# A change to a kernel

A Trainium2 kernel in raw Bass. Each change is traced through the code before it is run; then its result is given, and at the end why.

## The inputs

From the reference program:

~~~python
D_MODEL = 1024
BATCH = 1
SEQ = 512
DEPTH = 2
DEC_BATCH = 8
DEC_SEQ = 1
PAST_LEN = 512
PAGE_SIZE = 128
N_A_LAYERS = DEPTH // 2
N_B_LAYERS = DEPTH - N_A_LAYERS
SSM_EXPAND = 2
SSM_WIDTH = SSM_EXPAND * D_MODEL
SSM_GROUP = 16
SSM_GROUPS = SSM_WIDTH // SSM_GROUP
SSM_STATE = 64
SSM_CHUNK = 128
DT_MIN = 0.001
DT_MAX = 0.1
HEAD_DIM = 64
N_HEADS = D_MODEL // HEAD_DIM
ATTN_WIDTH = N_HEADS * HEAD_DIM
DILATION_GROUPS = ((128, 1), (512, 4), (2048, 16))
N_GROUPS = len(DILATION_GROUPS)
MAX_WINDOW = max(w for w, _ in DILATION_GROUPS)
ALIBI_MAX_EXP = 8.0
RMS_EPS = 1e-6
NEG_INF = -1e30
kernel_name = 'yoco_s5_dilated_alibi_step'
~~~

The reference program's inputs, by name, type and shape:

~~~text
x_prompt: float32 [1, 512, 1024]
x_sample: float32 [8, 1, 1024]
state_s5_re: float32 [1, 8, 128, 64]
state_s5_im: float32 [1, 8, 128, 64]
cache_kv: float32 [8, 512, 2, 16, 64]
a_norm_pre: float32 [1, 1024]
a_w_in: float32 [1, 1024, 4096]
a_lam_re: float32 [1, 128, 64]
a_lam_im: float32 [1, 128, 64]
a_log_dt: float32 [1, 128]
a_b_re: float32 [1, 128, 64, 16]
a_b_im: float32 [1, 128, 64, 16]
a_c_re: float32 [1, 128, 16, 64]
a_c_im: float32 [1, 128, 16, 64]
a_d: float32 [1, 2048]
a_w_glu: float32 [1, 2048, 4096]
a_b_glu: float32 [1, 4096]
a_w_out: float32 [1, 2048, 1024]
a_norm_post: float32 [1, 1024]
kv_norm: float32 [1024]
w_kv: float32 [1024, 2048]
b_norm_pre: float32 [1, 1024]
b_w_in: float32 [1, 1024, 4096]
b_w_out: float32 [1, 1024, 1024]
b_norm_post: float32 [1, 1024]
~~~

## The kernel

This version passes the check below. Parts that the changes do not touch are left out, as marked.

~~~python
import math
from contextlib import ExitStack
import concourse.bass as bass
from concourse import mybir
F32 = mybir.dt.float32
F32R = mybir.dt.float32r
ALU = mybir.AluOpType
ACT = mybir.ActivationFunctionType
AX_X = mybir.AxisListType.X
P = 128
D = 1024
DT = D // P
W2 = 2048
WT = W2 // P
SEQ = 512
NS = 8
TOK = SEQ + NS
CUTS = ((0, 256), (256, TOK))
G = 128
NP = G // 2
CH = 16
ST = 64
L = 8
NC = SEQ // L
EPS = 1e-6
C_FIRST = NC + 1
C_LAST = C_FIRST + NS
YC = C_FIRST + NS
UC = C_LAST + NS
V_APRE, V_APOST, V_KV, V_BPRE, V_BPOST, V_D, V_BGLU = 0, 8, 16, 24, 32, 40, 56
NVEC = 88
# ... lines 32 to 38 left out
        self.end = nc.sbuf_usable_end
    def at(self, name, shape, offset, dtype=F32):
        size = 4
        for n in shape[1:]:
            size *= n
        size = (size + 31) // 32 * 32
        assert self.base + offset + size <= self.end, (name, offset, size, self.end - self.base)
        return self.nc.alloc_sbuf_tensor_at(name, shape, dtype, offset=self.base + offset), offset + size
class Dense:
    def __init__(self, nc, mem, name, units, first):
        def sem(x):
            return nc.alloc_semaphore(f"{name}_{x}")
        self.nc = nc
        self.mem = mem
# ... lines 53 to 66 left out
    def split_lo(self, pool, n, s):
        pool.wait_ge(self.hi_ready, n + 1)
        pool.tensor_tensor(self.mem.wl[s][:, :, :], self.mem.raw[s][:, :, :],
                           self.mem.wh[s][:, :, :].bitcast(F32), ALU.subtract).then_inc(self.lo_ready, 1)
    def start(self, pe):
        pe.sem_inc(self.unit_read, 2)
        for a in range(2):
            pe.sem_inc(self.acc_free[a], 1)
    def load_first(self, sp, before=None, total=0):
        for n in range(2):
            if before:
                sp.wait_ge(before.lo_ready, total + n + 1)
            sp.dma_start(self.mem.raw[n][:, :, :], self.first[n]).then_inc(self.landed[n], 16)
    def split_hi_first(self, act, before=None, total=0):
# ... lines 81 to 85 left out
    def split_lo_first(self, pool):
        pool.sem_inc(self.lo_ready, 2)
# ... lines 88 to 92 left out
        nc, mem = self.nc, self.mem
# ... lines 94 to 102 left out
    def first_tiles(self, pe, xh, xl, wait_block):
        nc, mem = self.nc, self.mem
        for a in range(2):
            pe.wait_ge(self.acc_free[a], 1)
        pe.wait_ge(self.lo_ready, 4)
        for k in range(8):
            wait_block(k)
            for a in range(2):
                for i, (w, x) in enumerate(((mem.wh, xh), (mem.wh, xl), (mem.wl, xh))):
                    for lo, hi in CUTS:
                        ins = nc.tensor.matmul(mem.acc[a][:, 256 + lo:256 + hi], w[a][:, k, :], x[:, k, lo:hi],
                                               start=k == 0 and i == 0, stop=k == 7 and i == 2)
                if k == 7:
                    ins.then_inc(self.unit_read, 1)
    def tile(self, pe, t, a, turn, xh, xl):
        pe.wait_ge(self.acc_free[a], turn + 1)
        for u in range(self.units):
            slot = u if self.units == 2 else a
            self.multiply(pe, self.units * t + u, slot, a, xh, xl, 8 * u, u == 0, u == self.units - 1)
# ... lines 122 to 127 left out
def paired(eng, start, end, body):
    if start % 2:
        body(start, 1, start // 2)
        start += 1
    if end - start >= 4:
        with eng.Fori(start // 2, end // 2) as h:
            body(2 * h, 0, h)
            body(2 * h + 1, 1, h)
    else:
        for i in range(start, end // 2 * 2):
            body(i, i % 2, i // 2)
    if end % 2:
        body(end - 1, 0, end // 2)
def plan(nc):
    mem = Memory(nc)
    o = 0
    mem.ident, o = mem.at("ident", [P, P], o)
    mem.ones, o = mem.at("ones", [P, P], o)
    mem.vec, o = mem.at("vec", [P, NVEC], o)
    mem.cst, o = mem.at("cst", [P, 8], o)
    o = 2048
    mem.xT, o = mem.at("xT", [P, DT, TOK], o)
    mem.acth_at = o
    mem.acth, o = mem.at("act_hi", [P, WT, TOK], o, F32R)
    mem.actl_at = o
    mem.actl, o = mem.at("act_lo", [P, WT, TOK], o, F32R)
    mem.ring_at = o
    mem.raw, mem.wh, mem.wl = [], [], []
# ... lines 156 to 163 left out
    mem.rest = o
    return mem
def setup(nc, mem, ten, dram):
    R = mem.rest
    mem.XH, o = mem.at("XH", [P, C_LAST, 2, NP], R)
    mem.Ct, o = mem.at("Ct", [P, 2, NP, CH], o)
    mem.apow, o = mem.at("apow", [P, L + 1, 2, NP], o)
    mem.p3_at = o
    mem.Bt, o = mem.at("Bt", [P, 2, NP, CH], o)
    mem.cb, o = mem.at("cb", [P, L, 2, NP], o)
    mem.Xs, o = mem.at("Xs", [P, NS, 2, NP], o)
    mem.Ksb, o = mem.at("Ksb", [P, G, CH], o)
# ... lines 176 to 193 stand in the diff
        def sem(x):
            return nc.alloc_semaphore(f"setup_{x}")
        x_in, v_in, c_in, h_in, l_in, b_in = (sem(x) for x in ("x_in", "vec_in", "c_in", "h0_in", "lam_in", "b_in"))
        masks = sem("masks")
# ... lines 198 to 204 stand in the diff
            xp = ten["x_prompt"][0, :, :].rearrange("(c j) d -> j c d", j=L)
# ... lines 206 to 212 stand in the diff
            at = 0
            for name in ("a_norm_pre", "a_norm_post", "kv_norm", "b_norm_pre", "b_norm_post", "a_d", "a_b_glu"):
                v = ten[name] if name == "kv_norm" else ten[name][0, :]
# ... lines 216 to 223 stand in the diff
            pool.memset(mem.ones[:, :], 1.0)
            pool.memset(mem.cst[:, :], EPS)
            pool.memset(mem.XH[:, 0, :, :], 0.0).then_inc(masks, 1)
# ... lines 227 to 245 stand in the diff
                if f >= 2:
                    pe.wait_ge(free, f - 1)
                for b in range(4):
                    nc.tensor.transpose(acc[f % 2][:, P * b:P * b + P], xtok[:, b, P * f:P * f + P], mem.ident[:, :])
                nc.tensor.transpose(acc[f % 2][:, SEQ:SEQ + NS], xsam[:, P * f:P * f + P],
                                    mem.ident[0:NS, 0:NS]).then_inc(full, 1)
            pe.wait_ge(v_in, 16 * 7)
            pe.wait_ge(rows, 1)
            pe.wait_ge(free, 7)
            nc.tensor.transpose(acc[0][:, 0:NVEC], vrow[:, :], mem.ident[0:NVEC, 0:NVEC])
# ... lines 256 to 283 stand in the diff
            def link(ins):
# ... lines 285 to 291 stand in the diff
                                lam[:, q, :].rearrange("c (e p) -> c e p", e=2), dtb, ALU.mult)
            v.tensor_copy(lrow[:, 2:4, :], lam[:, :, :]).then_inc(rows, 1)
            for f in range(DT):
                v.wait_ge(full, f + 1)
# ... lines 296 to 362 stand in the diff
            return nc.alloc_semaphore(f"{name}_{x}")
        self.nc, self.mem, self.name = nc, mem, name
        self.sq = []
        self.tmp = []
        for s in range(2):
            t, at = mem.at(f"{name}_sq{s}", [P, TOK], at)
# ... lines 369 to 372 left out
        self.root, at = mem.at(f"{name}_root", [P, TOK], at)
        self.rstd, at = mem.at(f"{name}_rstd", [P, TOK], at)
        self.end = at
        self.squared, self.summed = sem("squared"), sem("summed")
        self.rooted, self.rstd_ready = sem("rooted"), sem("rstd_ready")
        self.scaled, self.act_hi, self.act_lo = sem("scaled"), sem("act_hi"), sem("act_lo")
    def start(self, pe):
        pe.sem_inc(self.summed, 2)
    def square(self, act, f, q, x):
        act.wait_ge(self.summed, f + 1)
        act.activation(self.sq[q][:, :], x, ACT.Square).then_inc(self.squared, 1)
    def add(self, pe, f, q, first=False, last=False):
        pe.wait_ge(self.squared, f + 1)
        for h, (lo, hi) in enumerate(CUTS):
            ins = self.nc.tensor.matmul(self.mem.aux[h][:, 0:hi - lo], self.mem.ones[:, :],
                                        self.sq[q][:, lo:hi], start=first, stop=last)
        ins.then_inc(self.summed, 1)
    def take_root(self, act):
        act.wait_ge(self.summed, DT + 2)
        for h, (lo, hi) in enumerate(CUTS):
            ins = act.activation(self.root[:, lo:hi], self.mem.aux[h][:, 0:hi - lo], ACT.Sqrt,
                                 scale=1.0 / D, bias=self.mem.cst[:, 0:1])
        ins.then_inc(self.rooted, 1)
    def invert(self, v):
        v.wait_ge(self.rooted, 1)
        v.reciprocal(self.rstd[:, :], self.root[:, :]).then_inc(self.rstd_ready, 1)
        v.wait_ge(self.rstd_ready, 1)
    def apply(self, v, gains, first, n0=0):
        mem = self.mem
        def low(f):
            v.wait_ge(self.act_hi, n0 + f + 1)
            v.tensor_tensor(mem.actl[:, first + f, :], self.tmp[f % 2][:, :],
                            mem.acth[:, first + f, :].bitcast(F32), ALU.subtract).then_inc(self.act_lo, 1)
        for f in range(DT):
            if f >= 2:
                v.wait_ge(self.act_lo, n0 + f - 1)
# ... lines 409 to 413 left out
        v.wait_ge(self.act_lo, n0 + DT)
    def apply_tile(self, v, gains, first, f, n0):
        mem = self.mem
# ... lines 417 to 419 left out
        v.tensor_tensor(mem.actl[:, first + f, :], self.tmp[f % 2][:, :],
                        mem.acth[:, first + f, :].bitcast(F32), ALU.subtract).then_inc(self.act_lo, 1)
        v.wait_ge(self.act_lo, n0 + f + 1)
    def apply_tile_hi(self, act, first, f, n0):
        act.wait_ge(self.scaled, n0 + f + 1)
        act.activation(self.mem.acth[:, first + f, :], self.tmp[f % 2][:, :], ACT.Copy).then_inc(self.act_hi, 1)
    def apply_hi(self, act, first, n0=0):
        for f in range(DT):
            act.wait_ge(self.scaled, n0 + f + 1)
            act.activation(self.mem.acth[:, first + f, :], self.tmp[f % 2][:, :], ACT.Copy).then_inc(self.act_hi, 1)
NB = 8
BG = G // NB
BP = BG // 2
def states(nc, mem, ten, dram):
# ... lines 434 to 438 left out
    tab, o = mem.at("b_tab", [P, BP, 2, P], o)
    tabT, o = mem.at("b_tabT", [P, BP, 2, P], o)
    a = mem.acth_at + DT * TOK * 4
    cbd, a = mem.at("c_blockdiag", [P, BP, 2, 2, CH], a)
    ust = []
    for s in range(2):
        t, a = mem.at(f"u_out{s}", [P, TOK], a)
        ust.append(t)
# ... lines 447 to 452 stand in the diff
    su_s = su[:, SEQ:TOK].rearrange("(g i) s -> i g s", i=CH)
    with ExitStack() as ctx:
        def sem(x):
# ... lines 456 to 462 stand in the diff
        tab_ready, mul_done = sem("tab_ready"), sem("mul_done")
        tr_full, tr_free = sem("tr_full"), sem("tr_free")
        k_full, k_free = sem("k_full"), sem("k_free")
        x_full, x_free = sem("x_full"), sem("x_free")
        block = ctx.enter_context(nc.Block())
        @block.sync
        def _(sp):
# ... lines 470 to 472 left out
            def store_and_gather(b, s):
# ... lines 474 to 478 left out
                for j in range(L):
                    sp.dma_start(U[s][CH * j:CH * j + CH, :, 0:NC], su_p[j, :, cols(b, BG), :]).then_inc(U_in[s], 16)
                sp.dma_start(U[s][0:CH, :, C_FIRST:C_LAST], su_s[:, cols(b, BG), :]).then_inc(U_in[s], 16)
                sp.dma_start(U[s][P - CH:P, :, C_LAST:UC], su_s[:, cols(b, BG), :]).then_inc(U_in[s], 16)
            sp.sem_inc(u_stored, 32)
            sp.wait_ge(zeroed, 2)
            def batch(b, q, h):
                load(b)
                store_and_gather(b - 1, 1 - q)
            paired(sp, 1, NB, batch)
            nxt.load_first(sp, dn, WT)
            store_and_gather(NB - 1, 1)
        @block.gpsimd
        def _(pool):
            for s in range(2):
                pool.memset(U[s][:, :, :], 0.0).then_inc(zeroed, 1)
            pool.memset(cbd[:, :, :, :, :], 0.0).then_inc(zeroed, 1)
            paired(pool, 2, WT, lambda n, q, h: dn.split_lo(pool, n, q))
# ... lines 497 to 506 stand in the diff
                act.activation(ust[i][:, :], columns(mem.acc[i]), ACT.Copy).then_inc(u_copied, 1)
                act.wait_ge(u_copied, m + 1)
                act.sem_inc(dn.acc_free[i], 1)
            def copy_tab(b):
                for r in range(4):
                    act.wait_ge(tr_full, 4 * b + r + 1)
                    act.activation(tabT[:, 2 * r:2 * r + 2, :, :],
                                   aux[r % 2][:, :].rearrange("p (c z m) -> p c z m", c=2, z=2),
                                   ACT.Copy).then_inc(tr_free, 1)
            def batch(b, q, h):
                for i in range(2):
                    copy_u(2 * b - 2 + i, i, b - 1)
                    dn.split_hi(act, 2 * b + i, i, b)
                copy_tab(b - 1)
            paired(act, 1, NB, batch)
            for i in range(2):
                copy_u(WT - 2 + i, i, NB - 1)
            nxt.split_hi_first(act, dn, WT)
            copy_tab(NB - 1)
# ... lines 526 to 533 stand in the diff
            def build(b):
                def coef(z):
                    return mem.cb[:, :, z, cols(b, BP)].rearrange("p j c -> p c j").unsqueeze(3).broadcast_to([P, BP, L, CH])
                def inp(z):
                    return mem.Bt[:, z, cols(b, BP), :].unsqueeze(2).broadcast_to([P, BP, L, CH])
                for z in range(2):
# ... lines 540 to 543 left out
                    v.tensor_tensor(tab[:, :, z, :], t1[:, :, :, :].rearrange("p c j i -> p c (j i)"),
                                    t2[:, :, :, :].rearrange("p c j i -> p c (j i)"),
                                    ALU.subtract if z == 0 else ALU.add).then_inc(mul_done, 1)
# ... lines 547 to 552 left out
            def copy_k(b):
                v.wait_ge(k_full, b + 1)
                v.tensor_copy(mem.Ksb[:, cols(b, BG), :], aux[2][:, 0:BG * CH].rearrange("p (g o) -> p g o", o=CH)).then_inc(k_free, 1)
# ... lines 556 to 566 left out
            def batch(b, q, h):
                build(b)
                copy_x(b - 1)
                copy_k(b)
            paired(v, 1, NB, batch)
# ... lines 572 to 585 stand in the diff
                    pe.wait_ge(tr_free, 4 * b + r + 1)
                    for c in range(2):
                        for z in range(2):
                            ins = nc.tensor.transpose(aux[r % 2][:, 256 * c + P * z:256 * c + P * z + P],
                                                      tab[:, 2 * r + c, z, :], mem.ident[:, :])
# ... lines 591 to 597 left out
            def inputs(b, s, turn):
                pe.wait_ge(U_in[s], 160 * turn + 160)
                pe.wait_ge(tr_free, 4 * b + 6)
                pe.wait_ge(k_free, b + 1)
                for r in range(4):
                    pe.wait_ge(x_free, 4 * b + r + 1)
                    for c in range(2 * r, 2 * r + 2):
                        for z in range(2):
                            for e in range(2):
                                at = UC * (2 * (c % 2) + z)
                                ins = nc.tensor.matmul(aux[2 + r % 2][64 * e:64 * e + 64, at:at + UC],
# ... lines 609 to 623 stand in the diff
    zst = []
    for s in range(2):
        t, o = mem.at(f"z_out{s}", [P, TOK], o)
        zst.append(t)
    a8i, o = mem.at("a8_im_signed", [P, 2, NP], o)
    m1, o = mem.at("scan_m1", [P, 2, NP], o)
    m2, o = mem.at("scan_m2", [P, 2, NP], o)
# ... lines 631 to 635 left out
    aux = mem.aux
    w = blocks(ten["a_w_in"][0, :, :])
    kk = dram["k"].rearrange("i g (t o) -> i g t o", o=CH)
    with ExitStack() as ctx:
        def sem(x):
            return nc.alloc_semaphore(f"scan_{x}")
        dn = mem.z_proj
# ... lines 643 to 648 left out
        def _(sp):
            for s in range(2):
                sp.sem_inc(z_stored[s], 16)
            for j in range(L):
                sp.dma_start(kk[:, :, 14 - j, :], mem.Ksb[CH * j:CH * j + CH, :, :]).then_inc(k_stored, 16)
            sp.wait_ge(zeroed, 1)
            for t in range(7):
                sp.dma_start(kk[:, :, t, :], zer[0:CH, :, :, :].rearrange("p z c o -> p (z c) o")).then_inc(k_stored, 16)
# ... lines 657 to 659 left out
            def tile(m, i, h):
                dn.load(sp, m, i, w[:, :, bass.ds(W2 + m * P, P)])
                store(m - 2, i)
# ... lines 663 to 674 left out
        def _(pool):
            pool.memset(zer[0:CH, :, :, :], 0.0).then_inc(zeroed, 1)
            paired(pool, 2, WT, lambda n, q, h: dn.split_lo(pool, n, q))
        @block.scalar
        def _(act):
            def silu(m, i, h):
# ... lines 681 to 684 left out
                act.sem_inc(dn.acc_free[i], 1)
            def tile(m, i, h):
                silu(m - 2, i, h - 1)
                dn.split_hi(act, m, i, h)
# ... lines 689 to 692 left out
        def _(v):
            a8 = mem.apow[:, L, 0, :].unsqueeze(1).broadcast_to([P, 2, NP])
            v.tensor_scalar(a8i[:, 0, :], mem.apow[:, L, 1, :], -1.0, None, ALU.mult)
            v.tensor_copy(a8i[:, 1, :], mem.apow[:, L, 1, :]).then_inc(step, 1)
            v.wait_ge(step, 1)
            with v.Fori(0, NC // 4) as h:
                for q in range(4):
# ... lines 700 to 706 left out
                    v.tensor_tensor(m1[:, :, :], m1[:, :, :], m2[:, :, :], ALU.add).then_inc(step, 1)
                    v.wait_ge(step, 3 * c + 3)
                    v.tensor_tensor(now, now, m1[:, :, :], ALU.add).then_inc(step, 1)
                    v.wait_ge(step, 3 * c + 4)
            count = [0]
            def link(ins):
                count[0] += 1
                ins.then_inc(fin, 1)
                v.wait_ge(fin, count[0])
            hr = mem.XH[:, C_FIRST:C_LAST, 0, :]
            hi = mem.XH[:, C_FIRST:C_LAST, 1, :]
            ar = mem.apow[:, 1, 0, :].unsqueeze(1).broadcast_to([P, NS, NP])
            ai = mem.apow[:, 1, 1, :].unsqueeze(1).broadcast_to([P, NS, NP])
# ... lines 720 to 725 left out
            v.sem_inc(ended, 1)
            rows = srow[:, :, :, :].rearrange("p z s m -> p (z s) m")
            for r in range(5):
                n = min(4, 18 - 4 * r)
                v.wait_ge(s_full, r + 1)
                v.tensor_copy(rows[:, 4 * r:4 * r + n, :],
                              aux[r % 4][0:NP, 0:P * n].rearrange("p (s m) -> p s m", m=P)).then_inc(s_free, 1)
        @block.tensor
        def _(pe):
            dn.start(pe)
            paired(pe, 0, WT, lambda m, a, h: dn.tile(pe, m, a, h, mem.acth, mem.actl))
# ... lines 737 to 744 left out
def outputs(nc, mem, ten, dram):
# ... lines 746 to 759 left out
    mem.glu = nxt = Dense(nc, mem, "glu", 2, [w_glu[:, 8 * n:8 * n + 8, W2:W2 + P] for n in range(2)])
    assert o <= mem.rest
    aux = mem.aux
# ... lines 763 to 767 left out
    with ExitStack() as ctx:
        def sem(x):
            return nc.alloc_semaphore(f"outputs_{x}")
# ... lines 771 to 780 left out
        def _(sp):
            for s in range(2):
                sp.sem_inc(y_stored[s], 16)
            sp.wait_ge(zeroed, 4)
            def load(b, s):
                sp.wait_ge(y_full, 2 * b + 2)
                for j in range(L):
                    sp.dma_start(T[s][CH * j:CH * j + CH, :, :], kk[:, cols(b, BG), CH * (7 - j):CH * (15 - j)]).then_inc(T_in[s], 16)
                    sp.dma_start(U[s][CH * j:CH * j + CH, :, 0:NC], su_p[j, :, cols(b, BG), :]).then_inc(U_in[s], 16)
                sp.dma_start(U[s][0:CH, :, C_FIRST:C_LAST], su_s[:, cols(b, BG), :]).then_inc(U_in[s], 16)
# ... lines 791 to 799 left out
            def batch(b, q, h):
                load(b, q)
                fetch(b - 2, q, h - 1)
            paired(sp, 2, NB, batch)
            sp.wait_ge(mul, 6 * NB + 1)
# ... lines 805 to 814 left out
        def _(pe):
            pe.sem_inc(y_full, 4)
            def batch(b, s, turn):
# ... lines 818 to 834 left out
        def _(act):
# ... lines 836 to 844 left out
            def store_y(b, s):
                act.wait_ge(y_copied, 4 * b + 8)
                for j in range(L):
                    act.dma_start(sy_p[j, :, cols(b, BG), :], Y[s][CH * j:CH * j + CH, :, 0:NC]).then_inc(y_stored[s], 16)
                act.dma_start(sy_s[:, cols(b, BG), :], Y[s][0:CH, :, C_FIRST:C_LAST]).then_inc(y_stored[s], 16)
            def gelu(m, i):
# ... lines 851 to 853 left out
                act.activation(mem.acth[:, bass.ds(m, 1), :].rearrange("p o n -> p (o n)"), yt[i][:, :], ACT.Copy).then_inc(hi_r, 1)
# ... lines 855 to 858 left out
            def batch(b, q, h):
                for i in range(2):
                    gelu(2 * b - 4 + i, i)
                copy_y(b, q, h)
                store_y(b, q)
# ... lines 864 to 869 left out
        def _(v):
# ... lines 871 to 874 left out
            def build(b, s):
# ... lines 876 to 892 left out
                for r in range(2):
                    v.wait_ge(y_full, 2 * b + r + 3)
                    pairs = bass.ds(b * BP + BP // 2 * r, BP // 2)
# ... lines 896 to 912 left out
            def batch(b, q, h):
                build(b, q)
                for i in range(2):
                    add_skip(2 * b - 4 + i, i, b - 2)
                for i in range(2):
                    low(2 * b - 4 + i, i)
# ... lines 919 to 924 left out
def glu(nc, mem, ten, dram):
    o = mem.rest
    mem.yh, o = mem.at("y_hi", [P, WT, TOK], o, F32R)
    mem.yl, o = mem.at("y_lo", [P, WT, TOK], o, F32R)
    mem.glu_end = o
# ... lines 930 to 935 left out
    with ExitStack() as ctx:
        def sem(x):
            return nc.alloc_semaphore(f"gate_{x}")
        dn = mem.glu
        w_out = blocks(ten["a_w_out"][0, :, :])
        mem.a_out = nxt = Dense(nc, mem, "a_out", 2, [w_out[:, 8 * n:8 * n + 8, 0:P] for n in range(2)])
# ... lines 942 to 947 left out
            def tile(i, s, h, have=0):
                for a in range(have, 2):
                    for u in range(2):
                        at = bass.ds((i + WT) * P - a * W2, P)
                        dn.load(sp, 4 * i + 2 * a + u, u, w[:, 8 * u:8 * u + 8, at])
                sp.wait_ge(prod, i + 1)
                sp.dma_start(zt[s][:, :], dram["z"][cols(i), :]).then_inc(z_in[s], 16)
# ... lines 955 to 963 left out
        def _(pe):
            dn.start(pe)
            paired(pe, 0, 2 * WT, lambda m, a, h: dn.tile(pe, m, a, h, mem.acth, mem.actl))
# ... lines 967 to 971 left out
            def tile(i, s, h, first=False):
                if not first:
                    dn.split_hi(act, 4 * i, 0, 2 * i)
                    dn.split_hi(act, 4 * i + 1, 1, 2 * i)
                    high(i - 1, 1 - s)
                dn.split_hi(act, 4 * i + 2, 0, 2 * i + 1)
                dn.wait_tile(act, 2 * i)
                act.wait_ge(gated, i)
                act.activation(sg[s][:, :], columns(mem.acc[0]), ACT.Sigmoid,
                               bias=mem.vec[:, bass.ds(V_BGLU + WT + i, 1)]).then_inc(dn.acc_free[0], 1)
                dn.split_hi(act, 4 * i + 3, 1, 2 * i + 1)
# ... lines 983 to 1005 left out
def residual(nc, mem, name, dn, ten_w, units, xh, xl, gains, o_at, norm_at, natural=False, next_norm=None, nxt=None):
    ot, o = mem.at(f"{name}_o", [P, DT, TOK], o_at)
    w = blocks(ten_w)
    with ExitStack() as ctx:
        def sem(x):
            return nc.alloc_semaphore(f"{name}_{x}")
        nm = Norm(nc, mem, name + "_post", norm_at)
# ... lines 1013 to 1016 left out
            def tile(m, a, h):
                for u in range(units):
                    s = u if units == 2 else a
                    dn.load(sp, units * m + u, s, w[:, 8 * u:8 * u + 8, cols(m)])
# ... lines 1021 to 1029 left out
        def _(act):
            def square(m, q, h):
                act.wait_ge(dn.acc_free[q], h + 2)
                nm.square(act, m, q, ot[:, bass.ds(m, 1), :].rearrange("p o n -> p (o n)"))
            def tile(m, a, h, first=False):
                if units == 2:
                    dn.split_hi(act, 2 * m, 0, m)
                else:
                    dn.split_hi(act, m, a, h)
                if not first:
                    square(m - 2, a, h - 1)
                if units == 2:
                    dn.split_hi(act, 2 * m + 1, 1, m)
# ... lines 1043 to 1059 left out
            def tile(m, a, h):
                dn.tile(pe, m, a, h, xh, xl)
                nm.add(pe, m - 1, 1 - a)
# ... lines 1063 to 1074 left out
            def tile(m, a, h):
                dn.wait_tile(v, m)
                x = ot[:, bass.ds(m, 1), :].rearrange("p o n -> p (o n)")
                if natural:
                    v.tensor_copy(x[:, 0:SEQ].rearrange("p (j c) -> p j c", j=L),
                                  columns(mem.acc[a])[:, 0:SEQ].rearrange("p (c j) -> p j c", j=L))
                    v.tensor_copy(x[:, SEQ:TOK], columns(mem.acc[a])[:, SEQ:TOK]).then_inc(dn.acc_free[a], 1)
                else:
                    v.tensor_copy(x, columns(mem.acc[a])).then_inc(dn.acc_free[a], 1)
# ... lines 1084 to 1094 left out
    mem.kv_norm = Norm(nc, mem, "norm_kv", mem.glu_end + 6 * TOK * 4)
    wk = blocks(ten["w_kv"])
    mem.proj = Dense(nc, mem, "proj", 1, [wk[:, :, cols(n)] for n in range(2)])
    residual(nc, mem, "a_out", mem.a_out, ten["a_w_out"][0, :, :], 2, mem.yh, mem.yl, V_APOST, mem.acth_at, mem.glu_end,
             next_norm=mem.kv_norm, nxt=mem.proj)
def project(nc, mem, ten, dram):
    o = mem.rest
    mem.kv, o = mem.at("kvT", [P, 2 * DT, TOK], o)
    mem.v_at = mem.rest + DT * TOK * 4
    mem.q_at = o
    mem.q, o = mem.at("qT", [P, 3 * DT, TOK], o)
    mem.zb, o = mem.at("zb", [P, DT, TOK], o)
    mem.stat_at = o
# ... lines 1108 to 1113 left out
    with ExitStack() as ctx:
        def sem(x):
            return nc.alloc_semaphore(f"proj_{x}")
        dn = mem.proj
        nm = mem.kv_norm
# ... lines 1119 to 1127 left out
        def _(pe):
            dn.start(pe)
            dn.first_tiles(pe, mem.acth[:, 0:DT, :], mem.actl[:, 0:DT, :], lambda k: pe.wait_ge(nm.act_lo, k + 1))
            paired(pe, 2, 2 * DT, lambda m, a, h: dn.tile(pe, m, a, h, mem.acth[:, 0:DT, :], mem.actl[:, 0:DT, :]))
            pe.wait_ge(nm.act_lo, 2 * DT)
            paired(pe, 2 * DT, 6 * DT, lambda m, a, h: dn.tile(pe, m, a, h, mem.acth[:, DT:, :], mem.actl[:, DT:, :]))
# ... lines 1134 to 1169 left out
def token_rows(nc, mem, ten, dram):
    o = mem.acth_at
    mem.vnat, o = mem.at("v_block", [P, 4, D], o)
    mem.vres, o = mem.at("v_residue", [P, 4, D], o)
    mem.attn_at = o
# ... lines 1175 to 1178 left out
    acc = mem.acc
    with ExitStack() as ctx:
        def sem(x):
            return nc.alloc_semaphore(f"rows_{x}")
        full, moved_a, moved_v, stored = sem("full"), sem("moved_act"), sem("moved_dve"), sem("stored")
# ... lines 1184 to 1244 left out
def attention(nc, mem, ten, dram):
# ... lines 1246 to 1258 left out
    mem.o_nat, _ = mem.at("o_nat", [P, 4, D], mem.v_at)
# ... lines 1260 to 1265 left out
    aux, acc = mem.aux, mem.acc
    const = ten["constants"]
    with ExitStack() as ctx:
        def sem(x):
            return nc.alloc_semaphore(f"attn_{x}")
        c_in = sem("constants_in")
# ... lines 1272 to 1274 left out
        dve = sem("dve_chain")
# ... lines 1276 to 1350 left out
        def _(v):
            count = [0]
            def link(ins):
                count[0] += 1
                ins.then_inc(dve, 1)
                v.wait_ge(dve, count[0])
# ... lines 1357 to 1446 left out
def decode_attention(nc, mem, ten, dram):
# ... lines 1448 to 1457 left out
    at = mem.q_at
    for s in range(NV):
        t, at = mem.at(f"v_rows{s}", [P, 2, D], at)
        vring.append(t)
    qhi, _ = mem.at("q_new_hi", [NS, 3, D], at, F32R)
# ... lines 1463 to 1477 left out
    mem.od, _ = mem.at("d_out", [P, DT, NS], mem.stat_at)
    acc, aux = mem.acc, mem.aux
    spans = ((0, P + 1, 1), (P + 1, P + 1, 1), (2 * (P + 1), 33, 4))
    with ExitStack() as ctx:
        def sem(x):
            return nc.alloc_semaphore(f"decode_{x}")
        c_in, zeroed = sem("constants_in"), sem("zeroed")
# ... lines 1485 to 1491 left out
        dve = sem("dve_chain")
# ... lines 1493 to 1582 left out
        def _(v):
            count = [0]
            def link(ins):
                count[0] += 1
                ins.then_inc(dve, 1)
                v.wait_ge(dve, count[0])
# ... lines 1589 to 1644 left out
def gate_output(nc, mem, ten, dram):
# ... lines 1646 to 1650 left out
    aux = mem.aux
    w_out = blocks(ten["b_w_out"][0, :, :])
    mem.b_out = nxt = Dense(nc, mem, "b_out", 1, [w_out[:, :, cols(n)] for n in range(2)])
    with ExitStack() as ctx:
        def sem(x):
            return nc.alloc_semaphore(f"gate_o_{x}")
        full, prod, hi, lo = sem("transposed"), sem("product"), sem("hi_ready"), sem("lo_ready")
# ... lines 1658 to 1695 left out
def write_y(nc, mem, ten, dram):
    yo, o = mem.at("y_rows", [P, 4, D], mem.acth_at)
    ys, o = mem.at("y_sample_rows", [NS, D], o)
    acc = mem.acc
    with ExitStack() as ctx:
        def sem(x):
            return nc.alloc_semaphore(f"write_{x}")
        full, moved_a, moved_v, stored = sem("transposed"), sem("moved_act"), sem("moved_dve"), sem("stored")
# ... lines 1704 to 1746 left out
def trunk(nc, ten, phases=99):
    mem = plan(nc)
# ... lines 1749 to 1755 left out
    with ExitStack() as ctx:
        mem.acc = [ctx.enter_context(nc.psum_tensor(f"acc{a}", [P, 1024], F32)) for a in range(2)]
        mem.aux = [ctx.enter_context(nc.psum_tensor(f"aux{a}", [P, 512], F32)) for a in range(4)]
        mem.cache_moved = nc.alloc_semaphore("cache_moved")
        parts = (setup, states, gate_and_scan, outputs, glu, ssm_out,
# ... lines 1761 to 1785 left out
    arrays, ten = {}, {}
# ... lines 1787 to 1789 left out
        ten[name] = nc.dram_tensor(name, a.shape, mybir.dt.from_np(a.dtype), kind="ExternalInput").ap()
# ... lines 1791 to 1793 left out
        ten[name] = nc.dram_tensor(name, shape, F32, kind="ExternalOutput").ap()
# ... lines 1795 to 1797 left out
~~~

## The check

Each version is built for the chip and then run in the instruction-level simulator with its race detector on. The run must end, and the outputs must be finite and agree with the reference within bounds. A version can fail by a data race, a semaphore race, a deadlock, NaN or inf, wrong values, a read of memory that it has not written, or a refusal by the build. The simulator fills memory that was never written with NaN and refuses most reads of bytes that still belong to an earlier tile. The race detector takes semaphore waits and drains, with what follows from them, as order. Queue order serves between TensorE's matmuls and transposes, except in the row-tile case below; on another engine it does not order a compute instruction's write after an earlier compute instruction's read, whatever the distance. It also counts as data races, when nothing orders them, two engines on one PSUM bank and 32-partition quadrant, reads included; two matmuls from different row tiles of one tiling mode into one bank and quadrant; and two Pool instructions in which different Q7 cores both read or both write the same 16 partitions, the cores being counted from each operand's start partition. A wait on an engine's compute instruction covers its earlier compute instructions. Most reads of SBUF or PSUM bytes last written under another tensor's name are refused, padding included.

## Change 1, to the kernel above

~~~diff
--- before.py
+++ after.py
@@ -176,18 +176,18 @@
     mem.p1_at = o
     a = mem.acth_at
     xtok, a = mem.at("xtok", [P, SEQ // P, D], a)
-    xsam, a = mem.at("xsam", [NS, D], a)
-    crow, a = mem.at("crow", [P, 2, 8, P], a)
+    crow, a = mem.at("crow", [P, 2, 8, P], mem.acth_at + DT * TOK * 4)
     h0row, a = mem.at("h0row", [NP, 2, NS, P], a)
-    vrow, a = mem.at("vrow", [NVEC, P], a)
+    assert a <= mem.actl_at
+    mem.norm_a = nm = Norm(nc, mem, "norm_a", mem.actl_at + DT * TOK * 4)
+    xsam, a = mem.at("xsam", [NS, D], nm.end)
+    vrow, a = mem.at("vrow", [NVEC, P], mem.p1_at)
     lam, a = mem.at("lam", [NP, 2, P], a)
     ldt, a = mem.at("ldt", [NP, 2], a)
     dtr, a = mem.at("dtr", [NP, 2], a)
     lrow, a = mem.at("lrow", [NP, 4, P], a)
-    ls, a = mem.at("ls", [P, 4, NP], a)
-    w, a = mem.at("disc", [P, 16, NP], a)
-    tm, a = mem.at("powtmp", [P, 4, 4, NP], a)
-    acc = mem.acc
+    mem.ls, _ = mem.at("ls", [P, 4, NP], mem.p1_at + 4 * (2 * BG * UC + 2 * BP * 2 * P))
+    acc, aux = mem.acc, mem.aux
     w_in = blocks(ten["a_w_in"][0, :, :])
     mem.u_proj = dn = Dense(nc, mem, "u_proj", 1, [w_in[:, :, cols(n)] for n in range(2)])
     with ExitStack() as ctx:
@@ -198,7 +198,7 @@
         full, free = sem("transposed"), sem("moved")
         rows = sem("rows")
         dve = sem("dve_chain")
-        a_in, a_out = sem("act_ask"), sem("act_done")
+        dt_ready = sem("dt_ready")
         block = ctx.enter_context(nc.Block())
         @block.sync
         def _(sp):
@@ -206,7 +206,6 @@
             for j in range(L):
                 sp.dma_start(xtok[64 * (j % 2):64 * (j % 2) + 64, j // 2, :], xp[j]).then_inc(x_in, 16)
             sp.dma_start(xsam[:, :], ten["x_sample"][:, 0, :]).then_inc(x_in, 16)
-            dn.load_first(sp)
             for ri, name in enumerate(("a_lam_re", "a_lam_im")):
                 sp.dma_start(lam[:, ri, :], ten[name][0, :, :].rearrange("(c e) p -> c (e p)", e=2)).then_inc(l_in, 16)
             sp.dma_start(ldt[:, :], ten["a_log_dt"][0, :].rearrange("(c e) -> c e", e=2)).then_inc(l_in, 16)
@@ -216,8 +215,19 @@
                 n = v.shape[0] // P
                 sp.dma_start(vrow[at:at + n, :], v.rearrange("(f p) -> f p", p=P)).then_inc(v_in, 16)
                 at += n
+            dn.load_first(sp)
+            for ri, name in enumerate(("a_c_re", "a_c_im")):
+                c = ten[name][0, :, :, :].rearrange("(c e) o p -> e c o p", e=2)
+                for t in range(8):
+                    for e in range(2):
+                        sp.dma_start(crow[:, ri, t, 64 * e:64 * e + 64], c[e, 8 * t:8 * t + 8, :, :]).then_inc(c_in, 16)
             for ri, name in enumerate(("state_s5_re", "state_s5_im")):
                 sp.dma_start(h0row[:, ri, :, :], ten[name][0, :, :, :].rearrange("s (c e) p -> c s (e p)", e=2)).then_inc(h_in, 16)
+            for ri, name in enumerate(("a_b_re", "a_b_im")):
+                b = ten[name][0, :, :, :].rearrange("(c e) p i -> e p c i", e=2)
+                for e in range(2):
+                    sp.dma_start(mem.Bt[64 * e:64 * e + 64, ri, :, :], b[e]).then_inc(b_in, 16)
+            sp.wait_ge(b_in, 64)
         @block.gpsimd
         def _(pool):
             pool.memset(mem.ident[:, :], 0.0).then_inc(masks, 1)
@@ -227,19 +237,11 @@
             pool.wait_ge(masks, 2)
             pool.affine_select(out=mem.ident[:, :], in_=mem.ident[:, :], compare_op=ALU.not_equal, fill=1.0,
                                base=0, pattern=[[-1, P]], channel_multiplier=1).then_inc(masks, 1)
-            for ri, name in enumerate(("a_c_re", "a_c_im")):
-                c = ten[name][0, :, :, :].rearrange("(c e) o p -> e c o p", e=2)
-                for t in range(8):
-                    for e in range(2):
-                        pool.dma_start(crow[:, ri, t, 64 * e:64 * e + 64], c[e, 8 * t:8 * t + 8, :, :]).then_inc(c_in, 16)
-            for ri, name in enumerate(("a_b_re", "a_b_im")):
-                b = ten[name][0, :, :, :].rearrange("(c e) p i -> e p c i", e=2)
-                for e in range(2):
-                    pool.dma_start(mem.Bt[64 * e:64 * e + 64, ri, :, :], b[e]).then_inc(b_in, 16)
             dn.split_lo_first(pool)
-            pool.wait_ge(b_in, 64)
         @block.tensor
         def _(pe):
+            dn.start(pe)
+            nm.start(pe)
             pe.wait_ge(masks, 3)
             pe.wait_ge(x_in, 16 * 9)
             for f in range(DT):
@@ -256,28 +258,34 @@
             for q in range(4):
                 ins = nc.tensor.transpose(acc[0][:, 512 + NP * q:512 + NP * q + NP], lrow[:, q, :], mem.ident[0:NP, 0:NP])
             ins.then_inc(full, 1)
+            for f in range(DT):
+                nm.add(pe, f, f % 2, f == 0, f == DT - 1)
+            pe.wait_ge(free, 9)
+            dn.first_tiles(pe, mem.acth, mem.actl, lambda k: pe.wait_ge(nm.act_lo, k + 1))
             pe.wait_ge(c_in, 16 * 32)
-            for ri in range(2):
-                pe.wait_ge(free, 8 + ri)
-                for t in range(8):
-                    ins = nc.tensor.transpose(acc[1 - ri][:, P * t:P * t + P], crow[:, ri, t, :], mem.ident[:, :])
+            for r in range(4):
+                if r >= 2:
+                    pe.wait_ge(free, 8 + r)
+                for t in range(4):
+                    ins = nc.tensor.transpose(aux[2 + r % 2][:, P * t:P * t + P], crow[:, r // 2, 4 * (r % 2) + t, :],
+                                              mem.ident[:, :])
                 ins.then_inc(full, 1)
             pe.wait_ge(h_in, 32)
-            pe.wait_ge(free, 10)
             for ri in range(2):
+                pe.wait_ge(free, 12 + ri)
                 for s in range(NS):
-                    q = ri * NS + s
-                    ins = nc.tensor.transpose(acc[1][:, NP * q:NP * q + NP], h0row[:, ri, s, :], mem.ident[0:NP, 0:NP])
-            ins.then_inc(full, 1)
+                    ins = nc.tensor.transpose(aux[2 + ri][:, NP * s:NP * s + NP], h0row[:, ri, s, :], mem.ident[0:NP, 0:NP])
+                ins.then_inc(full, 1)
         @block.scalar
         def _(act):
+            act.wait_ge(l_in, 48)
+            act.activation(dtr[:, :], ldt[:, :], ACT.Exp).then_inc(dt_ready, 1)
+            for f in range(DT):
+                act.wait_ge(free, f + 1)
+                nm.square(act, f, f % 2, mem.xT[:, f, :])
+            nm.take_root(act)
             dn.split_hi_first(act)
-            act.wait_ge(l_in, 48)
-            act.activation(dtr[:, :], ldt[:, :], ACT.Exp).then_inc(a_out, 1)
-            act.wait_ge(a_in, 1)
-            act.activation(w[:, 0, :], ls[:, 0, :], ACT.Exp).then_inc(a_out, 1)
-            act.wait_ge(a_in, 2)
-            act.activation(w[:, 5:7, :], w[:, 3:5, :], ACT.Sin).then_inc(a_out, 1)
+            nm.apply_hi(act, 0)
         @block.vector
         def _(v):
             count = [0]
@@ -285,7 +293,7 @@
                 count[0] += 1
                 ins.then_inc(dve, 1)
                 v.wait_ge(dve, count[0])
-            v.wait_ge(a_out, 1)
+            v.wait_ge(dt_ready, 1)
             dtb = dtr[:, :].unsqueeze(2).broadcast_to([NP, 2, ST])
             for q in range(2):
                 v.tensor_tensor(lrow[:, q, :].rearrange("c (e p) -> c e p", e=2),
@@ -296,67 +304,17 @@
                 v.tensor_copy(mem.xT[:, f, :], acc[f % 2][:, 0:TOK]).then_inc(free, 1)
             v.wait_ge(full, 9)
             v.tensor_copy(mem.vec[:, :], acc[0][:, 0:NVEC])
-            link(v.tensor_copy(ls[:, :, :], acc[0][:, 512:768].rearrange("p (q c) -> p q c", q=4)))
+            link(v.tensor_copy(mem.ls[:, :, :], acc[0][:, 512:768].rearrange("p (q c) -> p q c", q=4)))
             v.sem_inc(free, 1)
-            v.sem_inc(a_in, 1)
+            nm.invert(v)
+            nm.apply(v, V_APRE, 0)
+            for r in range(4):
+                v.wait_ge(full, 10 + r)
+                pairs = slice(NP // 2 * (r % 2), NP // 2 * (r % 2) + NP // 2)
+                v.tensor_copy(mem.Ct[:, r // 2, pairs, :], aux[2 + r % 2][:, :].rearrange("p (c o) -> p c o", o=CH)).then_inc(free, 1)
             for ri in range(2):
-                v.wait_ge(full, 10 + ri)
-                v.tensor_copy(mem.Ct[:, ri, :, :], acc[1 - ri][:, :].rearrange("p (c o) -> p c o", o=CH)).then_inc(free, 1)
-            v.wait_ge(full, 12)
-            for ri in range(2):
-                v.tensor_copy(mem.XH[:, C_FIRST:C_LAST, ri, :],
-                              acc[1][:, 512 * ri:512 * ri + 512].rearrange("p (s c) -> p s c", s=NS))
-            magic = 1.5 * 2.0 ** 23
-            parts = (6.28125, 0.0019340515136718750, 2 * math.pi - 6.28125 - 0.0019340515136718750)
-            link(v.tensor_scalar(w[:, 1, :], ls[:, 1, :], 1.0 / (2 * math.pi), magic, ALU.mult, ALU.add))
-            link(v.tensor_scalar(w[:, 1, :], w[:, 1, :], -magic, None, ALU.add))
-            link(v.scalar_tensor_tensor(w[:, 2, :], w[:, 1, :], -parts[0], ls[:, 1, :], ALU.mult, ALU.add))
-            link(v.scalar_tensor_tensor(w[:, 2, :], w[:, 1, :], -parts[1], w[:, 2, :], ALU.mult, ALU.add))
-            link(v.scalar_tensor_tensor(w[:, 2, :], w[:, 1, :], -parts[2], w[:, 2, :], ALU.mult, ALU.add))
-            top = 3.1415925
-            link(v.tensor_scalar(w[:, 3, :], w[:, 2, :], top, -top, ALU.min, ALU.max))
-            link(v.tensor_scalar(w[:, 7, :], w[:, 3, :], -1.0, None, ALU.mult))
-            link(v.tensor_tensor(w[:, 7, :], w[:, 7, :], w[:, 3, :], ALU.max))
-            link(v.tensor_scalar(w[:, 4, :], w[:, 7, :], -1.0, math.pi / 2, ALU.mult, ALU.add))
-            v.sem_inc(a_in, 1)
-            v.memset(mem.apow[:, 0, 0, :], 1.0)
-            link(v.memset(mem.apow[:, 0, 1, :], 0.0))
-            v.wait_ge(a_out, 3)
-            v.tensor_tensor(mem.apow[:, 1, 0, :], w[:, 0, :], w[:, 6, :], ALU.mult)
-            link(v.tensor_tensor(mem.apow[:, 1, 1, :], w[:, 0, :], w[:, 5, :], ALU.mult))
-            nr, ar, ai, lr, li = w[:, 8, :], mem.apow[:, 1, 0, :], mem.apow[:, 1, 1, :], ls[:, 2, :], ls[:, 3, :]
-            v.tensor_scalar(nr, ar, -1.0, None, ALU.add)
-            v.tensor_tensor(w[:, 9, :], lr, lr, ALU.mult)
-            link(v.tensor_tensor(w[:, 10, :], li, li, ALU.mult))
-            link(v.tensor_tensor(w[:, 9, :], w[:, 9, :], w[:, 10, :], ALU.add))
-            v.reciprocal(w[:, 11, :], w[:, 9, :])
-            v.tensor_tensor(w[:, 12, :], nr, lr, ALU.mult)
-            v.tensor_tensor(w[:, 13, :], ai, li, ALU.mult)
-            v.tensor_tensor(w[:, 14, :], ai, lr, ALU.mult)
-            link(v.tensor_tensor(w[:, 15, :], nr, li, ALU.mult))
-            v.tensor_tensor(w[:, 12, :], w[:, 12, :], w[:, 13, :], ALU.add)
-            link(v.tensor_tensor(w[:, 14, :], w[:, 14, :], w[:, 15, :], ALU.subtract))
-            cr, ci = w[:, 1, :], w[:, 2, :]
-            v.tensor_tensor(cr, w[:, 12, :], w[:, 11, :], ALU.mult)
-            link(v.tensor_tensor(ci, w[:, 14, :], w[:, 11, :], ALU.mult))
-            for n in (1, 2, 4):
-                ar, ai = mem.apow[:, 1:n + 1, 0, :], mem.apow[:, 1:n + 1, 1, :]
-                br = mem.apow[:, n, 0, :].unsqueeze(1).broadcast_to([P, n, NP])
-                bi = mem.apow[:, n, 1, :].unsqueeze(1).broadcast_to([P, n, NP])
-                v.tensor_tensor(tm[:, 0, 0:n, :], ar, br, ALU.mult)
-                v.tensor_tensor(tm[:, 1, 0:n, :], ai, bi, ALU.mult)
-                v.tensor_tensor(tm[:, 2, 0:n, :], ar, bi, ALU.mult)
-                link(v.tensor_tensor(tm[:, 3, 0:n, :], ai, br, ALU.mult))
-                v.tensor_tensor(mem.apow[:, n + 1:2 * n + 1, 0, :], tm[:, 0, 0:n, :], tm[:, 1, 0:n, :], ALU.subtract)
-                link(v.tensor_tensor(mem.apow[:, n + 1:2 * n + 1, 1, :], tm[:, 2, 0:n, :], tm[:, 3, 0:n, :], ALU.add))
-            for j in range(L):
-                ar, ai = mem.apow[:, L - 1 - j, 0, :], mem.apow[:, L - 1 - j, 1, :]
-                v.tensor_tensor(tm[:, 0, 0, :], ar, cr, ALU.mult)
-                v.tensor_tensor(tm[:, 1, 0, :], ai, ci, ALU.mult)
-                v.tensor_tensor(tm[:, 2, 0, :], ar, ci, ALU.mult)
-                link(v.tensor_tensor(tm[:, 3, 0, :], ai, cr, ALU.mult))
-                v.tensor_tensor(mem.cb[:, j, 0, :], tm[:, 0, 0, :], tm[:, 1, 0, :], ALU.subtract)
-                link(v.tensor_tensor(mem.cb[:, j, 1, :], tm[:, 2, 0, :], tm[:, 3, 0, :], ALU.add))
+                v.wait_ge(full, 14 + ri)
+                v.tensor_copy(mem.XH[:, C_FIRST:C_LAST, ri, :], aux[2 + ri][:, :].rearrange("p (s c) -> p s c", s=NS))
 class Norm:
     def __init__(self, nc, mem, name, at):
         def sem(x):
@@ -447,6 +405,9 @@
     t1, a = mem.at("tab_t1", [P, BP, L, CH], a)
     t2, a = mem.at("tab_t2", [P, BP, L, CH], a)
     assert a <= mem.actl_at
+    tm, _ = mem.at("powtmp", [P, 4, 4, NP], a - 2 * BP * L * CH * 4)
+    dw, _ = mem.at("disc", [P, 16, NP], mem.norm_a.end)
+    ls = mem.ls
     aux = mem.aux
     su, w = dram["u"], blocks(ten["a_w_in"][0, :, :])
     su_p = su[:, 0:SEQ].rearrange("(g i) (j c) -> j i g c", i=CH, j=L)
@@ -456,7 +417,7 @@
             return nc.alloc_semaphore(f"states_{x}")
         dn = mem.u_proj
         mem.z_proj = nxt = Dense(nc, mem, "z_proj", 1, [w[:, :, W2 + P * n:W2 + P * n + P] for n in range(2)])
-        nm = Norm(nc, mem, "norm_a", mem.actl_at + DT * TOK * 4)
+        dve, a_in, a_out = sem("dve_chain"), sem("act_ask"), sem("act_done")
         zeroed = sem("zeroed")
         u_copied, u_stored = sem("u_copied"), sem("u_stored")
         U_in = [sem("U_in0"), sem("U_in1")]
@@ -497,10 +458,9 @@
             nxt.split_lo_first(pool)
         @block.scalar
         def _(act):
-            for f in range(DT):
-                nm.square(act, f, f % 2, mem.xT[:, f, :])
-            nm.take_root(act)
-            nm.apply_hi(act, 0)
+            act.activation(dw[:, 0, :], ls[:, 0, :], ACT.Exp).then_inc(a_out, 1)
+            act.wait_ge(a_in, 1)
+            act.activation(dw[:, 5:7, :], dw[:, 3:5, :], ACT.Sin).then_inc(a_out, 1)
             def copy_u(m, i, b):
                 dn.wait_tile(act, m)
                 act.wait_ge(u_stored, 32 * b + 32)
@@ -526,8 +486,62 @@
         @block.vector
         def _(v):
             v.sem_inc(mul_done, 1)
-            nm.invert(v)
-            nm.apply(v, V_APRE, 0)
+            count = [0]
+            def link(ins):
+                count[0] += 1
+                ins.then_inc(dve, 1)
+                v.wait_ge(dve, count[0])
+            magic = 1.5 * 2.0 ** 23
+            parts = (6.28125, 0.0019340515136718750, 2 * math.pi - 6.28125 - 0.0019340515136718750)
+            link(v.tensor_scalar(dw[:, 1, :], ls[:, 1, :], 1.0 / (2 * math.pi), magic, ALU.mult, ALU.add))
+            link(v.tensor_scalar(dw[:, 1, :], dw[:, 1, :], -magic, None, ALU.add))
+            link(v.scalar_tensor_tensor(dw[:, 2, :], dw[:, 1, :], -parts[0], ls[:, 1, :], ALU.mult, ALU.add))
+            link(v.scalar_tensor_tensor(dw[:, 2, :], dw[:, 1, :], -parts[1], dw[:, 2, :], ALU.mult, ALU.add))
+            link(v.scalar_tensor_tensor(dw[:, 2, :], dw[:, 1, :], -parts[2], dw[:, 2, :], ALU.mult, ALU.add))
+            top = 3.1415925
+            link(v.tensor_scalar(dw[:, 3, :], dw[:, 2, :], top, -top, ALU.min, ALU.max))
+            link(v.tensor_scalar(dw[:, 7, :], dw[:, 3, :], -1.0, None, ALU.mult))
+            link(v.tensor_tensor(dw[:, 7, :], dw[:, 7, :], dw[:, 3, :], ALU.max))
+            link(v.tensor_scalar(dw[:, 4, :], dw[:, 7, :], -1.0, math.pi / 2, ALU.mult, ALU.add))
+            v.sem_inc(a_in, 1)
+            v.memset(mem.apow[:, 0, 0, :], 1.0)
+            link(v.memset(mem.apow[:, 0, 1, :], 0.0))
+            v.wait_ge(a_out, 2)
+            v.tensor_tensor(mem.apow[:, 1, 0, :], dw[:, 0, :], dw[:, 6, :], ALU.mult)
+            link(v.tensor_tensor(mem.apow[:, 1, 1, :], dw[:, 0, :], dw[:, 5, :], ALU.mult))
+            nr, ar, ai, lr, li = dw[:, 8, :], mem.apow[:, 1, 0, :], mem.apow[:, 1, 1, :], ls[:, 2, :], ls[:, 3, :]
+            v.tensor_scalar(nr, ar, -1.0, None, ALU.add)
+            v.tensor_tensor(dw[:, 9, :], lr, lr, ALU.mult)
+            link(v.tensor_tensor(dw[:, 10, :], li, li, ALU.mult))
+            link(v.tensor_tensor(dw[:, 9, :], dw[:, 9, :], dw[:, 10, :], ALU.add))
+            v.reciprocal(dw[:, 11, :], dw[:, 9, :])
+            v.tensor_tensor(dw[:, 12, :], nr, lr, ALU.mult)
+            v.tensor_tensor(dw[:, 13, :], ai, li, ALU.mult)
+            v.tensor_tensor(dw[:, 14, :], ai, lr, ALU.mult)
+            link(v.tensor_tensor(dw[:, 15, :], nr, li, ALU.mult))
+            v.tensor_tensor(dw[:, 12, :], dw[:, 12, :], dw[:, 13, :], ALU.add)
+            link(v.tensor_tensor(dw[:, 14, :], dw[:, 14, :], dw[:, 15, :], ALU.subtract))
+            cr, ci = dw[:, 1, :], dw[:, 2, :]
+            v.tensor_tensor(cr, dw[:, 12, :], dw[:, 11, :], ALU.mult)
+            link(v.tensor_tensor(ci, dw[:, 14, :], dw[:, 11, :], ALU.mult))
+            for n in (1, 2, 4):
+                ar, ai = mem.apow[:, 1:n + 1, 0, :], mem.apow[:, 1:n + 1, 1, :]
+                br = mem.apow[:, n, 0, :].unsqueeze(1).broadcast_to([P, n, NP])
+                bi = mem.apow[:, n, 1, :].unsqueeze(1).broadcast_to([P, n, NP])
+                v.tensor_tensor(tm[:, 0, 0:n, :], ar, br, ALU.mult)
+                v.tensor_tensor(tm[:, 1, 0:n, :], ai, bi, ALU.mult)
+                v.tensor_tensor(tm[:, 2, 0:n, :], ar, bi, ALU.mult)
+                link(v.tensor_tensor(tm[:, 3, 0:n, :], ai, br, ALU.mult))
+                v.tensor_tensor(mem.apow[:, n + 1:2 * n + 1, 0, :], tm[:, 0, 0:n, :], tm[:, 1, 0:n, :], ALU.subtract)
+                link(v.tensor_tensor(mem.apow[:, n + 1:2 * n + 1, 1, :], tm[:, 2, 0:n, :], tm[:, 3, 0:n, :], ALU.add))
+            for j in range(L):
+                ar, ai = mem.apow[:, L - 1 - j, 0, :], mem.apow[:, L - 1 - j, 1, :]
+                v.tensor_tensor(tm[:, 0, 0, :], ar, cr, ALU.mult)
+                v.tensor_tensor(tm[:, 1, 0, :], ai, ci, ALU.mult)
+                v.tensor_tensor(tm[:, 2, 0, :], ar, ci, ALU.mult)
+                link(v.tensor_tensor(tm[:, 3, 0, :], ai, cr, ALU.mult))
+                v.tensor_tensor(mem.cb[:, j, 0, :], tm[:, 0, 0, :], tm[:, 1, 0, :], ALU.subtract)
+                link(v.tensor_tensor(mem.cb[:, j, 1, :], tm[:, 2, 0, :], tm[:, 3, 0, :], ALU.add))
             v.wait_ge(zeroed, 3)
             def pairs(x, b):
                 return x[:, cols(b, BP)]
@@ -572,14 +586,9 @@
             copy_x(NB - 1)
         @block.tensor
         def _(pe):
-            dn.start(pe)
-            nm.start(pe)
             pe.sem_inc(x_full, 8)
             pe.sem_inc(x_free, 2)
             pe.sem_inc(tr_free, 2)
-            for f in range(DT):
-                nm.add(pe, f, f % 2, f == 0, f == DT - 1)
-            pe.wait_ge(nm.act_lo, DT)
             def tables(b):
                 pe.wait_ge(tab_ready, b + 1)
                 for r in range(4):
@@ -609,15 +618,18 @@
                                                        tabT[:, c, z, 64 * e:64 * e + 64], U[s][:, 2 * c + e, :],
                                                        start=True, stop=True)
                     ins.then_inc(x_full, 1)
-            for i in range(2):
-                dn.tile(pe, i, i, 0, mem.acth, mem.actl)
-            tables(0)
-            def batch(b, q, h):
+            def u_tiles(b):
                 for i in range(2):
                     dn.tile(pe, 2 * b + i, i, b, mem.acth, mem.actl)
+            def batch(b, q, h):
+                u_tiles(b)
                 inputs(b - 1, 1 - q, h if q == 1 else h - 1)
                 tables(b)
-            paired(pe, 1, NB, batch)
+            u_tiles(1)
+            tables(0)
+            inputs(0, 0, 0)
+            tables(1)
+            paired(pe, 2, NB, batch)
             inputs(NB - 1, 1, NB // 2 - 1)
 def gate_and_scan(nc, mem, ten, dram):
     o = mem.p1_at
~~~

### Trace

1. Hunks in order.
 - Setup layout: `crow`, `h0row` move to `acth_at + DT*TOK*4`; `norm_a` is built here; `xsam` goes to `nm.end`, `vrow`..`lrow` to `p1_at`, `mem.ls` behind the states tables.
 - Semaphores: `a_in`, `a_out` give way to `dt_ready`.
 - SP: `load_first` issues later; `crow` and `Bt` loads move from Pool to SP with the `b_in` wait.
 - PE: `dn.start`, `nm.start`, eight `nm.add`, `first_tiles`; C and h0 transposes use `aux[2]`, `aux[3]`.
 - Act: Exp, squares, root, weight split, `apply_hi`.
 - DVE: invert and apply, then Ct and XH; the discretisation leaves.
 - States: `tm`, `dw`, `ls`; new `dve`, `a_in`, `a_out`; discretisation on Act and DVE; PE loses tiles 0 and 1 and the norm, and `tables(0)` follows `u_tiles(1)`.

2. Setup addresses, relative to `base`. `xT` is 2048..18688, `acth` 18688..51968, `actl` 51968..85248. `xtok` is 18688..35072 and `crow` starts at 35328, taking 8192 to 43520; `h0row` ends at 51712, so `assert a <= mem.actl_at` holds. `norm_a` starts at 51968+16640 = 68608 and needs six 2080-byte rows, ending at 81088. `xsam` ends at 85184, under 85248. The low halves `actl[0..7]` end at 68608. The only sharing inside setup is `xtok` with `acth[0..7]`.

3. Can `apply_hi` overwrite `xtok` while PE still reads it? Act reaches it through `act.wait_ge(free, f + 1)` for f up to 7, each `free` coming from a DVE copy after `v.wait_ge(full, f + 1)`, raised by the last transpose of tile f. `free` 8 therefore stands after all `xtok` reads. Ordered.

4. Upper end of memory. With six 4096-byte ring tiles (their lines are left out, the shapes follow from use) `rest` is 85248+24576 = 109824. XH 37376 → 147200, Ct 8192 → 155392, apow 4608 → 160000, Bt 8192 → 168192, cb 4096 → 172288, Xs 4096 → 176384, Ksb 8192 → 184576 = `p1_at`. `ls` is at 184576 + 4*(2*16*81 + 2*8*2*128) = 184576+26752 = 211328, ending at 212352. The Trainium skill gives about 208 KiB usable, 212992, leaving 640 bytes if `base` is near zero. `base` is set on a left-out line, so this remains a small residual risk.
 The offset matches two U tiles of 5184 plus `b_tab` and `b_tabT` of 8192 each; `ls` therefore begins where `tabT` ends, and the U memsets do not touch it. `vrow`..`lrow` end at 188224.

5. Constants of the norm, formerly behind a block end. `mem.ones` and `mem.cst` are memset by Pool before the XH memset, which raises `masks`; Pool waits for 2 and `affine_select` raises 3. PE has `pe.wait_ge(masks, 3)` before its first transpose, covering the earlier Pool writes. Act reads `cst` only after `act.wait_ge(self.summed, DT + 2)`, raised by PE after that wait. The chain covers both.

6. Norm counts. `summed` starts at 2. Square 0 needs 1, square 1 needs 2, square 2 needs 3 (add 0), square 7 needs 8 (add 5), so no `sq` slot is rewritten early. Root needs 10, after add 7. `invert` waits `rooted`. DVE's reads of `xT` in `apply` are ordered through rooted, summed, squared and `free` 8; `mem.vec` is covered by the next `link`. The scaling lines are left out.

7. Accumulators. PE has `pe.wait_ge(free, 9)` before `first_tiles`. Eight copies give 8, and `v.sem_inc(free, 1)` after the link on `mem.ls` gives 9, so DVE has read both `acc` tensors. The link's wait also covers the `vec` copy. `first_tiles` writes columns 256..512 in one bank and 512..776 in the next, each with its own start at k 0. `acc_free` is 1 from `dn.start`; `lo_ready` 4 is 2 plus two splits.

8. Does setup deadlock? Act: Exp after `l_in` 48 (three DMAs), `dt_ready`, squares. DVE: `dt_ready`, `rows`, copies. PE: transposes, `rows`, `free` 7, then adds. Act's `split_hi_first` needs only the landed weights; Pool then splits; Act's `apply_hi` pairs with DVE's apply; PE follows `act_lo` k+1. DVE asks for `full` 10 only after `act_lo` 8, and PE needs nothing from DVE between. It runs through.

9. C and h0. r=0 gives `full` 10 into `aux[2]`, r=1 gives 11 into `aux[3]`; r=2 waits `free` 10, the r=0 copy; r=3 waits 11. h0 waits 12 (the r=2 copy of `aux[2]`) and then 13; `full` reaches 14 and 15, as DVE expects. Four 128-column transposes give 32 pairs of 16, put at `32*(r%2)` with `r//2` as ri: same mapping as before. Eight 64-column transposes fill one bank. `aux[0]`/`aux[1]`, read by the root, are other banks.

10. Moved DMAs. `c_in` still receives 32*16, waited by PE; `h_in` 32, by PE; `b_in` 64, by `sp.wait_ge(b_in, 64)`. Plain copies without cast, so the hardware queue may issue them.

11. States scratch. `cbd` ends at 37376, two `ust` at 41536, t1 at 45632, t2 at 49728; `tm` is at 49728-8192 = 41536, exactly t1's 4096 bytes. Could `build(0)` write t1 over a pending `tm` read? The last reads are in the two `cb` writes, the second inside `link`, whose wait covers both. `dw` is 81088..85184 over dead `xsam`, and every row is written as `dw` before it is read. Setup's `ls` write lies behind the block end, as `xT` did for the old squares.

12. Act/DVE handshake. Exp raises `a_out` to 1 unconditionally; DVE raises `a_in` after linking `dw[4]`; Sin makes 2, and DVE waits 2. Unlinked writes (`dw[8]`, `dw[9]`, `dw[11..14]`) are followed by a link before use; cr and ci rewrite rows 1 and 2 after linked reads.

13. PE order in states. `copy_u(0)` finds `unit_read` 3 and `copy_u(1)` 4, both from setup, then `acc_free` becomes 2 each. `u_tiles(1)` runs tiles 2 and 3 at turn 1, needing 2 and splits 2 and 3, which Act does before `copy_tab(0)`; no circular wait on `tables(0)`. Next `inputs(0, 0, 0)` and `tables(1)` equal the old batch 1 with q=1, h=0. The Fori gives b=2: q=0, h=1, `inputs(1, 1, 0)`; last b=7, `inputs(6, 0, 3)`. DVE's build(0), build(1), `copy_x(0)` sequence meets the same table order as before.

14. Weighing. No unordered pair, unmet wait or unwritten read appears. The riskiest new access is `first_tiles` writing `acc` in setup, closed by `pe.wait_ge(free, 9)`; after it, the `acth` writes over `xtok`, closed by the `free` waits. The leading residual risk is the tight `ls` allocation, a build refusal if it ends past the usable memory. The forecast is a pass.

Verdict before the run: it passes the check (chance of passing: 83 in 100).

### Result

The version passed the check.

## Why change 1 passed

A near version was refused by the build:

~~~text
AssertionError: assertion failed: matches!(ap.space(py)?, MemoryType::SB | MemoryType::PSUM)
  line 1807, in kernel: trunk(nc, ten)
  line 1777, in trunk: f(nc, mem, ten, dram)
  line 459, in states: @block.scalar
  line 461, in _: act.activation(w[:, 0, :], ls[:, 0, :], ACT.Exp).then_inc(a_out, 1)
~~~

From that version to this one (the hunks that bear on the fault; one other is left out):

~~~diff
--- before.py
+++ after.py
@@ -407,5 +407,5 @@
     assert a <= mem.actl_at
     tm, _ = mem.at("powtmp", [P, 4, 4, NP], a - 2 * BP * L * CH * 4)
-    w, _ = mem.at("disc", [P, 16, NP], mem.norm_a.end)
+    dw, _ = mem.at("disc", [P, 16, NP], mem.norm_a.end)
     ls = mem.ls
     aux = mem.aux
@@ -459,7 +459,7 @@
         @block.scalar
         def _(act):
-            act.activation(w[:, 0, :], ls[:, 0, :], ACT.Exp).then_inc(a_out, 1)
+            act.activation(dw[:, 0, :], ls[:, 0, :], ACT.Exp).then_inc(a_out, 1)
             act.wait_ge(a_in, 1)
-            act.activation(w[:, 5:7, :], w[:, 3:5, :], ACT.Sin).then_inc(a_out, 1)
+            act.activation(dw[:, 5:7, :], dw[:, 3:5, :], ACT.Sin).then_inc(a_out, 1)
             def copy_u(m, i, b):
                 dn.wait_tile(act, m)
~~~

The easiest place to break is a Python name. In `states`, the scratch for the discretisation is allocated by `dw, _ = mem.at("disc", ...)`, and a few lines later the passing code has `su, w = dram["u"], blocks(ten["a_w_in"][0, :, :])`. In the near version the scratch was also called `w`, so that line rebound the name to a view of the weights in DRAM. The closures use the name later, so the first compute instruction built from it, `act.activation(w[:, 0, :], ls[:, 0, :], ACT.Exp)`, had a DRAM operand.

The message says just this: the operand's space must be `MemoryType::SB | MemoryType::PSUM`, and the frame is that activation in `states`. The deciding rule, that an activation operand lies in SBUF or PSUM, comes from the message. The rebinding is in the code.

With `dw` the two names stay apart: Act's Exp and Sin take the SBUF tensor and the weight loads keep the DRAM view. In the kernel before the change the same code used `w` safely, because it stood in `setup`, where the weights were named `w_in`.

The two riskiest new overwrites are ordered by printed lines: `pe.wait_ge(free, 9)` before `first_tiles` writes `acc`, and Act's `free` waits before `acth` overwrites `xtok`.

The trace in hindsight. The forecast was right. Steps 3, 7, 9, 11 and 13 carried it: the overwrite of `xtok`, the accumulators, the new PSUM use, the scratch under its own name, and the tile order. Step 11 noted that every row is written as `dw`, yet the trace never looked at the second binding of `w` in `states`, where the near version failed. 

The pass settles the doubt in step 4: `ls`, ending at 212352, fits, though `base` is set on a left-out line. The six ring tiles in step 4, the scaling of the norm in step 6 and `wait_tile` behind step 13 rested on left-out lines. The pass shows no fault in them in the simulator; on a chip they are not run.

To carry over. When code moves from one function into another, check each local name it brings against every later assignment in the new function, since closures there use the last binding and may hand an engine a DRAM view.
